# A change to a kernel

A Trainium2 kernel in Tile. Each change is traced through the code before it is run; then its result is given, and at the end why.

## The inputs

From the reference program:

~~~python
D_MODEL = 1024
BATCH = 1
SEQ = 256
DEPTH = 2
GRID_W = 64
EPS = 1e-6
NA_HEADS = 8
NA_HEAD_DIM = 64
NA_WIN_R = 8
NA_WIN_C = 16
NA_QCOLS = 16
NA_KCOLS = 2 * NA_WIN_C
GLA_HEADS = 4
GLA_DK = 64
GLA_DV = 128
GLA_GATE_RANK = 16
GLA_GATE_TAU = 16.0
GLA_CHUNK = 64
MLA_HEADS = 4
MLA_Q_RANK = 256
MLA_KV_RANK = 256
MLA_NOPE = 128
MLA_ROPE = 64
MLA_V = 128
MLA_QBLOCK = 128
ROPE_THETA = 10000.0
D_FF = 2816
N_BRANCH = 3
NA_W = NA_HEADS * NA_HEAD_DIM
GLA_QK_W = GLA_HEADS * GLA_DK
GLA_V_W = GLA_HEADS * GLA_DV
MLA_QK_HEAD = MLA_NOPE + MLA_ROPE
MLA_V_W = MLA_HEADS * MLA_V
IN_SPLITS = (NA_W, NA_W, NA_W,
             GLA_QK_W, GLA_QK_W, GLA_V_W, GLA_V_W, GLA_GATE_RANK, GLA_GATE_RANK,
             MLA_Q_RANK, MLA_KV_RANK, MLA_ROPE,
             N_BRANCH * D_MODEL)
D_IN = 6752
kernel_name = "hybrid_na_gla_mla_macaron_encoder"
~~~

The reference program's inputs, by name, type and shape:

~~~text
x: float32 [1, 256, 1024]
ffn1_norm: float32 [2, 1024]
ffn1_w1: float32 [2, 1024, 2816]
ffn1_w3: float32 [2, 1024, 2816]
ffn1_w2: float32 [2, 2816, 1024]
mix_norm: float32 [2, 1024]
w_in: float32 [2, 1024, 6752]
na_q_norm: float32 [2, 64]
na_k_norm: float32 [2, 64]
na_rpb: float32 [2, 8, 15, 31]
gla_gf_up: float32 [2, 16, 256]
gla_gf_bias: float32 [2, 256]
gla_gb_up: float32 [2, 16, 256]
gla_gb_bias: float32 [2, 256]
gla_out_norm: float32 [2, 128]
mla_cq_norm: float32 [2, 256]
mla_ckv_norm: float32 [2, 256]
mla_w_uq: float32 [2, 256, 768]
mla_w_ukv: float32 [2, 256, 1024]
mla_q_norm: float32 [2, 192]
mla_k_norm: float32 [2, 192]
w_br_na: float32 [2, 512, 1024]
w_br_gla: float32 [2, 512, 1024]
w_br_mla: float32 [2, 512, 1024]
w_out: float32 [2, 1024, 1024]
ffn2_norm: float32 [2, 1024]
ffn2_w1: float32 [2, 1024, 2816]
ffn2_w3: float32 [2, 1024, 2816]
ffn2_w2: float32 [2, 2816, 1024]
~~~

## The kernel

This version passes the check below. Parts that the changes do not touch are left out, as marked.

~~~python
import numpy as np
import concourse.bass as bass
import concourse.tile as tile
from concourse import mybir
F32 = mybir.dt.float32
F32R = mybir.dt.float32r
BF = mybir.dt.bfloat16
I32 = mybir.dt.int32
AF = mybir.ActivationFunctionType
ALU = mybir.AluOpType
AX = mybir.AxisListType
DEPTH = 2
D = 1024
SEQ = 256
DFF = 2816
NCH = DFF // 256
NB = DFF // 128
EPS = 1e-6
GATE0 = 416
GATEN = 408
SPLIT_AHEAD = 2
RAW_BUFS = 3
HL_BUFS = 4
S2_BUFS = 30
FIRST_W = 1
FIRST_R = 3
ROW = {}
_o = 0
for _n, _w in (("gn", 128), ("qn", 192), ("kn", 192), ("cq", 256), ("ckv", 256)):
    ROW[_n] = (_o, _o + _w)
    _o += _w
ROWN = _o
COL = {"naq": 0, "nak": 1, "gf": 2, "gb": 4}
COLN = 6
DIAG = ['x']
class Task:
    def __init__(self, gen, wait):
        self.gen, self.wait, self.done = gen, wait, False
def body(tc, T):
# ... lines 40 to 42 left out
    with ctx:
        ctx.enter_context(tc.manual_schedule())
        cst = ctx.enter_context(tc.tile_pool(name="cst", bufs=1))
        wp = ctx.enter_context(tc.tile_pool(name="wp", bufs=1))
        sp = ctx.enter_context(tc.tile_pool(name="sp", bufs=1))
        sm = ctx.enter_context(tc.tile_pool(name="sm", bufs=1))
        pp = ctx.enter_context(tc.tile_pool(name="pp", bufs=1, space=bass.MemoryType.PSUM))
        PE, ACT, DVE, POOL = nc.tensor, nc.scalar, nc.vector, nc.gpsimd
        def s2(shape=(128, 512), dt=F32):
            return sp.tile(list(shape), dt, name="s2", tag="s2", bufs=S2_BUFS)
        def small(n, dt=F32, tag="sm", bufs=24):
            return sm.tile([128, n], dt, name=tag, tag=tag, bufs=bufs)
        def bank(tag, bufs):
            return pp.tile([128, 512], F32, name=tag, tag=tag, bufs=bufs)
        acc_t = lambda: bank("acc", 4)
        tr_t = lambda: bank("ta", 4)
        at_t = lambda: bank("ta", 4)
        units = []
        for l in range(DEPTH):
            W = T["layers"][l]
            for c in range(NB):
                units.append((W["f1_w13"][c], 2048))
            for u in range(NCH):
                units.append((W["f1_w2"][u], 2048))
            def add(nm):
                for kh in range(2):
                    units.append((W["in_" + nm][kh], 2048))
# ... lines 70 to 95 left out
        NU = len(units)
        raws, hls = {}, {}
        st = {"dma": 0, "hi": 0, "lo": 0, "next": 0}
        def dma_to(i):
            while st["dma"] <= min(i, NU - 1):
                j = st["dma"]
                ap, F = units[j]
                r = wp.tile([128, 2048], F32, name="raw", tag="raw", bufs=RAW_BUFS)
                if j == 0:
                    for q in range(4):
                        nc.sync.dma_start(out=r[:, q * 512:q * 512 + 512], in_=ap[:, q * 512:q * 512 + 512])
                else:
                    nc.sync.dma_start(out=r[:, :F], in_=ap)
                raws[j] = r
                st["dma"] += 1
        def half(p):
            j, h = divmod(p, 2)
            F = units[j][1]
            return j, h, slice(h * F // 2, (h + 1) * F // 2)
        def emit_hi():
            j, h, sl = half(st["hi"])
            dma_to(j)
            if h == 0:
                hls[j] = wp.tile([128, 2, 2048], F32R, name="hl", tag="hl", bufs=HL_BUFS)
            ACT.activation(out=hls[j][:, 0, sl], in_=raws[j][:, sl], func=AF.Copy)
            st["hi"] += 1
        def emit_lo():
            j, h, sl = half(st["lo"])
            hl, r = hls[j], raws[j]
            DVE.tensor_tensor(out=hl[:, 1, sl], in0=r[:, sl], in1=hl[:, 0, sl].bitcast(F32), op=ALU.subtract)
            st["lo"] += 1
            if h == 1:
                del raws[j]
                dma_to(j + RAW_BUFS)
        def split_to(n):
            n = min(n, 2 * NU)
            while st["lo"] < n:
                if st["hi"] == st["lo"]:
                    emit_hi()
                emit_lo()
        def unit():
            i = st["next"]
            st["next"] += 1
            split_to(2 * i + 3)
            return hls[i]
        def fill():
            lim = 2 * min(st["next"] + SPLIT_AHEAD, NU)
            while st["lo"] < st["hi"]:
                emit_lo()
            for _ in range(2 if st["hi"] < lim - 1 else 1):
                if st["hi"] < lim:
                    emit_hi()
        tasks = []
        def step(tk):
            try:
                tk.wait = next(tk.gen) or 1
            except StopIteration:
                tk.done = True
                tasks.remove(tk)
        def tick(fill_last=False):
            if not fill_last:
                fill()
            for tk in list(tasks):
                if tk.done:
                    continue
                tk.wait -= 1
                if tk.wait <= 0:
                    step(tk)
            if fill_last:
                fill()
        def spawn(gen, wait=1):
            tk = Task(gen, wait)
            tasks.append(tk)
            return tk
        def finish(tk):
            if not tk.done and DIAG: DIAG.append((tk.gen.__name__, st['next']))
            while not tk.done:
                if DIAG: DIAG[-1]+=(1,)
                step(tk)
        x = cst.tile([128, 2, D], F32, name="x")
        idt = cst.tile([128, 128], F32, name="idt")
        xT = cst.tile([128, 2, 2, 8, 128], F32R, name="xT")
        gates = cst.tile([128, 2, 2048], F32, name="gates")
        rope = cst.tile([128, 2, 2, 64], F32, name="rope")
        scm = cst.tile([128, 512], F32, name="scm")
        am = cst.tile([128, 2, 128], I32, name="am")
        gcol = cst.tile([128, 8], F32, name="gcol")
        mhalf = cst.tile([128, 16], F32, name="mhalf")
        ones = cst.tile([128, 1], F32, name="ones")
        zT = cst.tile([32, 2, 128], F32, name="zT")
        def load_consts():
            nc.gpsimd.dma_start(out=rope, in_=T["rope"])
            nc.gpsimd.dma_start(out=scm, in_=T["scm"])
            nc.gpsimd.dma_start(out=am, in_=T["am"])
        def load_gain(ap):
            g = small(8, tag="gain", bufs=2)
            nc.gpsimd.dma_start(out=g, in_=ap)
            return g
        params = {}
        def load_params(l):
            W = T["layers"][l]
            row = sp.tile([128, ROWN], F32, name="row", tag="row", bufs=1)
            nc.gpsimd.dma_start(out=row, in_=W["row"].partition_broadcast(128))
            col = sp.tile([128, COLN], F32, name="col", tag="col", bufs=2)
            nc.gpsimd.dma_start(out=col, in_=W["col"])
            gup = sp.tile([32, 512], F32, name="gup", tag="gup", bufs=1)
            nc.gpsimd.dma_start(out=gup, in_=W["gup"])
            params[l] = (row, col, gup)
        def junk(n):
            return sp.tile([128, 1024], BF, name="junk", tag="junk", bufs=1)[:, :n]
        def rsqrt(ss, n, count, t=None):
            if t is None:
                DVE.tensor_scalar(ss[:, :n], ss[:, :n], 1.0 / count, EPS, op0=ALU.mult, op1=ALU.add)
            else:
                DVE.tensor_scalar(ss[:, :n], ss[:, :n], rs_sq[t, count], EPS, op0=ALU.mult, op1=ALU.add)
            r = small(n)
            POOL.tensor_tensor(out=r[:, :n], in0=ss[:, :n], in1=mhalf[:, :n], op=ALU.pow)
            if t is not None:
                DVE.tensor_scalar(r[:, :n], r[:, :n], rs_x[t], None, op0=ALU.mult)
            return r
        def split_bank(ps, hi, lo, n=512):
            ACT.activation(out=hi, in_=ps, func=AF.Copy)
            DVE.tensor_tensor(out=lo, in0=ps, in1=hi.bitcast(F32), op=ALU.subtract)
        rs_x = {}
        rs_sq, rs_b, ss_x = {}, {}, {}
        def xdst(t, h):
            return [xT[:, t, w, 4 * h:4 * h + 4, :].rearrange("p k n -> p (k n)") for w in range(2)]
# ... lines 223 to 243 left out
        def rs_task(t):
            ss = ss_x[t]
            DVE.tensor_tensor(out=ss[:, 0:1], in0=ss[:, 0:1], in1=ss[:, 1:2], op=ALU.add)
            r = rs_x[t] = small(1)
            DVE.tensor_scalar(ss[:, 1:2], ss[:, 0:1], 1.0 / D, EPS, op0=ALU.mult, op1=ALU.add)
            POOL.tensor_tensor(out=r, in0=ss[:, 1:2], in1=mhalf[:, 0:1], op=ALU.pow)
            yield 1
            for count in (64, 256):
                q = rs_sq[t, count] = small(1)
                DVE.tensor_scalar(q, r, r, 1.0 / count, op0=ALU.mult, op1=ALU.mult)
        def rs_ready():
            for t in range(2):
                finish(rs_tk[t])
        def rs_bcast():
            rs_ready()
            ps = tr_t()
            for t in range(2):
                PE.transpose(ps[:, t * 128:t * 128 + 128], rs_x[t].to_broadcast([128, 128]), idt)
            o = rs_b["x"] = sp.tile([128, 256], F32, name="rsb", tag="rsb", bufs=2)
            ACT.activation(out=o, in_=ps[:, :256], func=AF.Copy)
        def start_first():
            POOL.memset(mhalf, -0.5)
            POOL.memset(ones, 1.0)
            nc.gpsimd.dma_start(out=gcol, in_=T["gcol"])
            nc.gpsimd.dma_start(out=idt, in_=T["ident"])
            xr = [s2((128, 2, 256)) for _ in range(4)]
            for j in range(2):
                raws[j] = wp.tile([128, 2048], F32, name="raw", tag="raw", bufs=RAW_BUFS)
            for q in range(4):
                sl = slice(q * 512, q * 512 + 512)
                nc.sync.dma_start(out=xr[q], in_=T["xT"][:, 2 * q:2 * q + 2, :])
                nc.sync.dma_start(out=raws[0][:, sl], in_=units[0][0][:, sl])
            for p in range(2):
                sl = slice(p * 1024, p * 1024 + 1024)
                nc.sync.dma_start(out=raws[1][:, sl], in_=units[1][0][:, sl])
            st["dma"] = 2
            hl = hls[0] = wp.tile([128, 2, 2048], F32R, name="hl", tag="hl", bufs=HL_BUFS)
            st["hi"] = st["lo"] = 2
            dma_to(2)
            for t in range(2):
                nc.sync.dma_start(out=x[:, t, :], in_=T["x"][t * 128:(t + 1) * 128, :])
            def part(acc, hl, ks, b):
                o = acc[b][:, :256].rearrange("p (t n) -> p t n", t=2)
                for k in ks:
                    a = k * 256 + b * 128
                    mm(o, hl[:, 0, a:a + 128], xT[:, :, 0, k, :], k == 0, False)
                    mm(o, hl[:, 0, a:a + 128], xT[:, :, 1, k, :], False, False)
                    mm(o, hl[:, 1, a:a + 128], xT[:, :, 0, k, :], False, k == 7)
            accs = [[at_t(), at_t()], [acc_t(), acc_t()]]
            raw0 = raws[0]
            for q in range(4):
                sl = slice(q * 512, q * 512 + 512)
                ks = (2 * q, 2 * q + 1)
                for k in ks:
                    ACT.activation(out=xT[:, :, 0, k, :], in_=xr[q][:, k % 2, :].rearrange("p (t n) -> p t n", t=2),
                                   func=AF.Copy, scale=gcol[:, k:k + 1])
                ACT.activation(out=hl[:, 0, sl], in_=raw0[:, sl], func=AF.Copy)
                for k in ks:
                    DVE.scalar_tensor_tensor(out=xT[:, :, 1, k, :],
                                             in0=xr[q][:, k % 2, :].rearrange("p (t n) -> p t n", t=2),
                                             scalar=gcol[:, k:k + 1], in1=xT[:, :, 0, k, :].bitcast(F32),
                                             op0=ALU.mult, op1=ALU.subtract)
                DVE.tensor_tensor(out=hl[:, 1, sl], in0=raw0[:, sl], in1=hl[:, 0, sl].bitcast(F32), op=ALU.subtract)
                for b in range(2):
                    part(accs[0], hl, ks, b)
            st["next"] = 2
            for p in range(2):
                split_to(3 + p)
                for b in range(2):
                    part(accs[1], hls[1], range(4 * p, 4 * p + 4), b)
                if p == 0:
                    split_to(4)
            return accs
        def rs_first():
            yield FIRST_W
            for t in range(2):
                ss_x[t] = small(2)
                for h in range(2):
                    ACT.activation(out=junk(512), in_=x[:, t, h * 512:h * 512 + 512], func=AF.Square,
                                   accum_out=ss_x[t][:, h:h + 1])
            for t in range(2):
                rs_tk[t] = run(rs_task(t))
                step(rs_tk[t])
        def X(hl, k, t):
            return xT[:, t, hl, k, :]
        def mm(out, lhsT, rhs, start, stop):
            PE.matmul(out=out, lhsT=lhsT, rhs=rhs, start=start, stop=stop, skip_group_check=True)
        def burst(acc, lh, hl, ks, t, N, start, stop, k0=0):
            n = len(ks)
            for i, k in enumerate(ks):
                a, b = (i + k0) * N, (i + k0 + 1) * N
                mm(acc, lh(0, k, t), hl[:, 0, a:b], start and i == 0, False)
                mm(acc, lh(0, k, t), hl[:, 1, a:b], False, False)
                mm(acc, lh(1, k, t), hl[:, 0, a:b], False, stop and i == n - 1)
        def run(g):
            return spawn(g)
        def drain(f, t, acc):
            g = f(t, acc)
            if g is None:
                return None
            return run(g)
        def dense8(N, evac, pre=None, between=None):
            tks = []
            if pre is not None:
                ua, ub = unit(), unit()
                for t in range(2):
                    for h in range(2):
                        finish(pre[t, h])
                    acc = acc_t()
                    burst(acc[:, :N], X, ua, range(4), t, N, True, False)
                    tick(t == 0)
                    burst(acc[:, :N], X, ub, range(4, 8), t, N, False, True)
                    tks.append(drain(evac, t, acc))
                    tick()
                return tks
            accs = [acc_t(), acc_t()]
            for kh in range(2):
                u = unit()
                for t in range(2):
                    if kh == 0 and between:
                        between(t)
                    burst(accs[t][:, :N], X, u, range(4 * kh, 4 * kh + 4), t, N, kh == 0, kh == 1)
                    if kh:
                        tks.append(drain(evac, t, accs[t]))
                    tick()
            return tks
        def wide_out(first, lhs, nu, done):
            accs = {}
            hold = []
            for u in range(nu):
                hl = unit()
                if u >= nu - 2:
                    hold.append((u, hl))
                    continue
                for t in range(2):
# ... lines 379 to 392 left out
        def wide_burst(acc, lhs, u, hl, t, start, stop):
            for kk in range(2):
                s, e = start and kk == 0, stop and kk == 1
                for w in range(2):
                    for h in range(2):
                        mm(acc[h], lhs(0, u, kk, t), hl[:, w, kk * 1024 + h * 512:kk * 1024 + h * 512 + 512],
                           s and w == 0, False)
                for h in range(2):
                    mm(acc[h], lhs(1, u, kk, t), hl[:, 0, kk * 1024 + h * 512:kk * 1024 + h * 512 + 512], False, e)
        def ffn(norms, after, prefetch, first=None):
            uT = {}
            def tform(i, hl, t):
                acc = acc_t()
                burst(acc[:, :256], X, hl, range(8), t, 256, True, True)
                s = s2((128, 128))
                if not rs_tk[t].done and t not in rs_x:
                    step(rs_tk[t])
                ACT.activation(out=s, in_=acc[:, :128], func=AF.Silu, scale=rs_x[t])
                DVE.scalar_tensor_tensor(out=s, in0=acc[:, 128:256], scalar=rs_x[t], in1=s,
                                         op0=ALU.mult, op1=ALU.mult)
                return s
            def tr_task(us):
                ps = tr_t().rearrange("p (k t n) -> p k t n", k=2, t=2)
                for t in range(2):
                    for i in range(2):
                        PE.transpose(ps[:, i, t, :], us[i, t], idt)
                for i in range(2):
                    o = uT[i] = s2((128, 2, 256), F32R)
                    split_bank(ps[:, i].rearrange("p t n -> p (t n)"), o[:, 0, :], o[:, 1, :])
                return
                yield
# ... lines 424 to 438 left out
            def fform(i):
                hl = unit()
                acc = acc_t().rearrange("p (b n) -> p b n", b=2)
                for b in range(2):
                    o = acc[:, b, :].rearrange("p (t n) -> p t n", t=2)
                    for k in range(8):
                        a = k * 256 + b * 128
                        mm(o, hl[:, 0, a:a + 128], xT[:, :, 0, k, :], k == 0, False)
                        mm(o, hl[:, 0, a:a + 128], xT[:, :, 1, k, :], False, False)
                        mm(o, hl[:, 1, a:a + 128], xT[:, :, 0, k, :], False, k == 7)
                    if b == 0:
                        tick()
                if i == (FIRST_R if first is not None else 2):
                    if first is not None:
                        finish(rs1)
                    rs_bcast()
                    if first is not None:
                        for j in range(2):
                            drains[j] = run(fdrain(j, first[j][0][:, :256], first[j][1][:, :256]))
                        for j, a in held:
                            drains[j] = run(fdrain(j, a))
                if "x" in rs_b:
                    drains[i] = run(fdrain(i, acc))
                else:
                    held.append((i, acc))
                tick()
            us, drains, held = {}, {}, []
            if first is not None:
                rs1 = spawn(rs_first(), 1)
            if first is None:
                h2 = [unit(), unit()]
                for t in range(2):
                    finish(norms[t, 0])
                    finish(norms[t, 1])
                    for i in range(2):
                        us[i, t] = tform(i, h2[i], t)
                        tick(t == 0)
                utr = spawn(tr_task(us), 2)
            for i in range(2, NB):
                fform(i)
# ... lines 479 to 484 left out
            def lhs(hl, u, kk, t):
                if 2 * u + kk in drains:
                    finish(drains.pop(2 * u + kk))
                return uT[2 * u + kk][:, hl, t * 128:t * 128 + 128]
            def done(t, h, acc):
                sl = slice(h * 512, h * 512 + 512)
                DVE.scalar_tensor_tensor(out=x[:, t, sl], in0=acc, scalar=0.5, in1=x[:, t, sl],
                                         op0=ALU.mult, op1=ALU.add)
                after(t, h)
            wide_out(True, lhs, NCH, done)
        def mixer(l, norms, after, prefetch):
            W = T["layers"][l]
            row, col, gup = params.pop(l)
            R = {k: row[:, a:b] for k, (a, b) in ROW.items()}
# ... lines 499 to 502 left out
            def pow_(ss, n):
                r = small(n)
                POOL.tensor_tensor(out=r[:, :n], in0=ss[:, :n], in1=mhalf[:, :n], op=ALU.pow)
                return r
            def mean(ss, n, count, t=None):
                DVE.tensor_scalar(ss[:, :n], ss[:, :n], 1.0 / count if t is None else rs_sq[t, count], EPS,
                                  op0=ALU.mult, op1=ALU.add)
            def ev_gr(t, acc):
                s = sg[t] = s2()
                ACT.activation(out=s, in_=acc, func=AF.Silu, scale=rs_x[t])
                POOL.tensor_tensor(out=s.rearrange("p (h v) -> p h v", h=4),
                                   in0=s.rearrange("p (h v) -> p h v", h=4),
                                   in1=R["gn"][:, None, :].to_broadcast([128, 4, 128]), op=ALU.mult)
# ... lines 516 to 530 left out
            def c_task(deps):
                for d in deps:
                    finish(d)
                yield 1
                for j in range(2):
                    ps = tr_t().rearrange("p (k t n) -> p k t n", k=2, t=2)
                    for t in range(2):
                        for k in range(2):
                            PE.transpose(ps[:, k, t, :], cn[t][:, j * 256 + k * 128:j * 256 + k * 128 + 128], idt)
                    hi, lo = s2(dt=F32R), s2(dt=F32R)
                    split_bank(ps.rearrange("p k t n -> p (k t n)"), hi, lo)
                    cT[j] = (hi, lo)
                    yield 1
            def ev_r(t, acc):
                r = rl[t] = small(96, tag="rl", bufs=2)
                DVE.tensor_scalar(r, acc[:, :96], rs_x[t], None, op0=ALU.mult)
                ACT.activation(out=gates[:, t, :GATE0], in_=acc[:, 96:512], func=AF.Copy, scale=rs_x[t])
                ssr[t] = small(1)
                ACT.activation(out=junk(64), in_=r[:, :64], func=AF.Square, accum_out=ssr[t])
            def ev_g(g):
                def f(t, acc):
                    a = GATE0 + g * GATEN
                    ACT.activation(out=gates[:, t, a:a + GATEN], in_=acc[:, :GATEN], func=AF.Copy, scale=rs_x[t])
                return f
            def ev_nqk(nm):
                def f(t, acc):
                    sq = s2()
                    ACT.activation(out=sq, in_=acc, func=AF.Square)
                    ss = small(8)
                    DVE.tensor_reduce(out=ss, in_=sq.rearrange("p (h d) -> p h d", h=8), axis=AX.X, op=ALU.add)
                    mean(ss, 8, 64, t)
                    r = pow_(ss, 8)
                    yield 1
                    DVE.tensor_scalar(r, r, rs_x[t], None, op0=ALU.mult)
                    o = nqk[nm, t] = s2()
                    DVE.tensor_tensor(out=o.rearrange("p (h d) -> p h d", h=8),
                                      in0=acc.rearrange("p (h d) -> p h d", h=8),
                                      in1=r[:, :, None].to_broadcast([128, 8, 64]), op=ALU.mult)
                return f
            def ev_copy(dst):
                def f(t, acc):
                    dst[t] = s2()
                    ACT.activation(out=dst[t], in_=acc, func=AF.Copy, scale=rs_x[t])
                return f
            yT = {}
            def normalise(P, sums):
                rs = small(2)
                DVE.reciprocal(rs, sums)
                for t in range(2):
                    POOL.tensor_scalar(P[:, t, :], P[:, t, :], rs[:, t:t + 1], None, op0=ALU.mult)
            def p_trans(P, e):
                ps = tr_t().rearrange("p (b t n) -> p b t n", b=2, t=2)
                for t in range(2):
                    for b in range(2):
                        PE.transpose(ps[:, b, t, :], P[:, t, b * 128:b * 128 + 128], idt)
                o = s2((128, 2, 256))
                src = ps.rearrange("p b t n -> p b (t n)")
                if e:
                    ACT.activation(out=o, in_=src, func=AF.Copy)
                else:
                    DVE.tensor_copy(o, src)
                return o
            def ysplit(ps, key, j):
                hi, lo = s2(dt=F32R), s2(dt=F32R)
                split_bank(ps, hi, lo)
                yT[key, j] = (hi, lo)
            def four(src, base):
                ps = tr_t().rearrange("p (k t n) -> p k t n", k=2, t=2)
                for t in range(2):
                    for k in range(2):
                        a = base + k * 128
                        PE.transpose(ps[:, k, t, :], src[t][:, a:a + 128], idt)
                return ps.rearrange("p k t n -> p k (t n)")
            naT = {}
            def na_tr(nm, deps):
                for d in deps:
                    finish(d)
                yield 1
                for j in range(2):
                    ps = four([nqk[nm, 0], nqk[nm, 1]], j * 256)
                    o = naT[nm, j] = s2((128, 2, 256))
                    if nm == "q":
                        ACT.activation(out=o, in_=ps, func=AF.Copy, scale=gqk_na)
                    else:
                        DVE.tensor_copy(o, ps)
                    yield 1
            def na_chain(deps):
                for d in deps:
                    finish(d)
                bias = {}
                def bias_load(p):
                    if p < 4:
                        for h in (2 * p, 2 * p + 1):
                            bias[h] = s2((128, 2, 256))
                            nc.sync.dma_start(out=bias[h], in_=W["bias"][h])
                bias_load(0)
                yield 1
                Ps, PTs, sums = {}, {}, {}
                for i in range(4 + 2):
                    if i < 4:
                        bias_load(i + 1)
                        q, k = naT["q", i // 2], naT["k", i // 2]
                        ps = [at_t().rearrange("p (t n) -> p t n", t=2) for _ in range(2)]
                        for t in range(2):
                            for s in range(2):
                                r = slice(s * 64, s * 64 + 64)
                                mm(ps[s][:, t, :], q[r, i % 2, t * 128:t * 128 + 128], k[r, i % 2, :], True, True)
                        mx, sm_ = [], []
                        for s in range(2):
                            h = 2 * i + s
                            P = Ps[h] = s2((128, 2, 256))
                            m = small(2)
                            b = bias.pop(h)
                            for t in range(2):
                                DVE.tensor_tensor_reduce(out=P[:, t, :], in0=ps[s][:, t, :], in1=b[:, t, :], scale=1.0,
                                                         scalar=-3.0e38, op0=ALU.add, op1=ALU.max,
                                                         accum_out=m[:, t:t + 1])
                            DVE.tensor_scalar(m, m, -1.0, None, op0=ALU.mult)
                            mx.append(m)
                        for s in range(2):
                            h = 2 * i + s
                            sums[h] = small(2)
                            for t in range(2):
                                ACT.activation(out=Ps[h][:, t, :], in_=Ps[h][:, t, :], func=AF.Exp,
                                               bias=mx[s][:, t:t + 1], accum_out=sums[h][:, t:t + 1])
                    if i >= 2:
                        p = i - 2
                        ps = at_t()
                        for s in range(2):
                            h = 2 * p + s
                            PT = PTs.pop(h)
                            for b in range(2):
                                mm(ps[s * 64:s * 64 + 64, :256], nav[b][:, h * 64:h * 64 + 64], PT[:, b, :],
                                   b == 0, b == 1)
                        if p % 2 == 0:
                            yT["na", p // 2] = (s2(dt=F32R), s2(dt=F32R))
                        hi, lo = yT["na", p // 2]
                        sl = slice((p % 2) * 256, (p % 2) * 256 + 256)
                        split_bank(ps[:, :256], hi[:, sl], lo[:, sl])
                    yield 1
                    if i < 4:
                        for s in range(2):
                            normalise(Ps[2 * i + s], sums[2 * i + s])
                    if 1 <= i < 5:
                        for s in range(2):
                            h = 2 * (i - 1) + s
                            PTs[h] = p_trans(Ps.pop(h), s)
                    yield 1
            mq, mk, mv, mr = {}, {}, {}, {}
            def ev_uq(t, accs):
                ss = small(4)
                for h in range(4):
                    a = accs[h // 2]
                    ACT.activation(out=junk(192), in_=a[:, (h % 2) * 192:(h % 2) * 192 + 192], func=AF.Square,
                                   accum_out=ss[:, h:h + 1])
                mean(ss, 4, 192)
                r = pow_(ss, 4)
                yield 1
                mq[t] = s2()
                mr[t] = s2((128, 8, 64))
                for h in range(4):
                    a, o = accs[h // 2], (h % 2) * 192
                    DVE.scalar_tensor_tensor(out=mq[t][:, h * 128:h * 128 + 128], in0=a[:, o:o + 128],
                                             scalar=r[:, h:h + 1], in1=R["qn"][:, :128], op0=ALU.mult, op1=ALU.mult)
                    DVE.scalar_tensor_tensor(out=mr[t][:, h, :], in0=a[:, o + 128:o + 192],
                                             scalar=r[:, h:h + 1], in1=R["qn"][:, 128:], op0=ALU.mult, op1=ALU.mult)
            def ev_ukv(t, accs):
                ss = small(4)
                for h in range(4):
# ... lines 700 to 711 left out
                for h in range(4):
# ... lines 713 to 715 left out
                    DVE.scalar_tensor_tensor(out=mr[t][:, 4 + h, :], in0=rl[t][:, :64],
                                             scalar=r[:, h:h + 1], in1=R["kn"][:, 128:], op0=ALU.mult, op1=ALU.mult)
            def up_proj(j, N, ev, tks):
                hl = unit()
                def go(t):
                    accs = [at_t(), at_t()]
                    for c in range(2):
                        acc = accs[c]
                        for k in range(2):
                            a, b = k * 2 * N + c * N, k * 2 * N + c * N + N
                            xh = cT[j][0][:, k * 256 + t * 128:k * 256 + t * 128 + 128]
                            xl = cT[j][1][:, k * 256 + t * 128:k * 256 + t * 128 + 128]
                            mm(acc[:, :N], xh, hl[:, 0, a:b], k == 0, False)
                            mm(acc[:, :N], xh, hl[:, 1, a:b], False, False)
                            mm(acc[:, :N], xl, hl[:, 0, a:b], False, k == 1)
                    tks.append(drain(ev, t, accs))
                    tick()
                return go
            mT = {}
            def mla_chain(deps):
# ... lines 736 to 773 left out
                for i in range(2 + 2):
                    if i < 2:
# ... lines 776 to 789 left out
                        for s in range(2):
                            h = 2 * i + s
                            P = Ps[h] = s2((128, 2, 256))
# ... lines 793 to 796 left out
                    if i >= 2:
                        p = i - 2
                        ps = at_t().rearrange("p (k n) -> p k n", k=2)
                        for s in range(2):
                            h = 2 * p + s
                            PT = PTs.pop(h)
# ... lines 803 to 865 left out
            def gla_chain(deps):
# ... lines 867 to 899 left out
                S = {}
# ... lines 901 to 960 left out
                yield 1
            m_tk = dense8(512, ev_m, norms)
            c_tk = spawn(c_task(m_tk), 1)
            dense8(512, ev_gr)
            rs_bcast()
            dense8(512, ev_r)
            prefetch()
            finish(c_tk)
            u_tk = []
            dense8(512, ev_copy(nav), between=up_proj(0, 384, ev_uq, u_tk))
            nq = dense8(512, ev_nqk("q"))
            q_tk = spawn(na_tr("q", nq), 1)
            dense8(512, ev_copy(gvt), between=up_proj(1, 512, ev_ukv, u_tk))
            mla_tk = spawn(mla_chain(u_tk), 1)
            nk = dense8(512, ev_nqk("k"))
            k_tk = spawn(na_tr("k", nk), 1)
            gl_tk = spawn(gla_gates(), 2)
            for j, nm in enumerate(("q", "k")):
                hl = unit()
# ... lines 980 to 998 left out
            def sig_task():
                for q in range(4):
                    for t in range(2):
                        sl = slice(q * 512, q * 512 + 512)
                        ACT.activation(out=gates[:, t, sl], in_=gates[:, t, sl], func=AF.Sigmoid)
                        yield 1
            sig_tk = spawn(sig_task())
            late = {}
            def ev_late(h):
                def f(t, acc):
                    late[h, t] = s2()
                    ACT.activation(out=late[h, t], in_=acc, func=AF.Sigmoid, scale=rs_x[t])
                return f
# ... lines 1012 to 1036 left out
            def mix_task(h, t):
                m = mixed.pop((h, t))
                ps = tr_t()
                for k in range(4):
                    PE.transpose(ps[:, k * 128:k * 128 + 128], m[:, k * 128:k * 128 + 128], idt)
                split_bank(ps, *xdst(t, h))
                return
                yield
# ... lines 1045 to 1050 left out
            def lhs(hl, u, kk, t):
                finish(mt[u // 2, t])
                return X(hl, 2 * u + kk, t)
            def done(t, h, acc):
                sl = slice(h * 512, h * 512 + 512)
                DVE.tensor_tensor(out=x[:, t, sl], in0=acc, in1=x[:, t, sl], op=ALU.add)
                after(t, h)
            wide_out(True, lhs, 4, done)
        def spawner(ap, into, params_of=None):
            G = []
            def f(t, h):
                into[t, h] = spawn(norm_task(t, h, G[0]), 1)
            def prefetch():
                G.append(load_gain(ap))
                if params_of is not None:
                    load_params(params_of)
            return f, prefetch
        first = start_first()
        n = None
        for l in range(DEPTH):
            W = T["layers"][l]
# ... lines 1072 to 1077 left out
            else:
                def out(t, h):
                    sl = slice(h * 512, h * 512 + 512)
                    nc.sync.dma_start(out=T["out"][t * 128:(t + 1) * 128, sl], in_=x[:, t, sl])
                ffn(n2, out, lambda: None)
def _tok(a):
    return np.ascontiguousarray(a)
def _k4(w):
    n = w.shape[1]
    return _tok(w.reshape(2, 4, 128, n).transpose(0, 2, 1, 3).reshape(2, 128, 4 * n))
def _kt(w, kk):
    k, n = w.shape
    return _tok(w.reshape(k // (128 * kk), kk, 128, n).transpose(0, 2, 1, 3).reshape(k // (128 * kk), 128, kk * n))
def _rel_index():
    W, R = 64, SEQ // 64
    tok = np.arange(SEQ)
    r, c = tok // W, tok % W
    c0 = np.clip(c - 8, 0, W - 16)
    ok = (c[None, :] >= c0[:, None]) & (c[None, :] < c0[:, None] + 16)
    dr = r[None, :] - r[:, None] + 7
    dc = np.clip(c[None, :] - c[:, None] + 15, 0, 30)
    return dr, dc, ok
def _rope():
    half = 32
    import jax
    import jax.numpy as jnp
    with jax.default_device(jax.devices("cpu")[0]):
        inv = 10000.0 ** (-jnp.arange(half, dtype=jnp.float32) / half)
        ang = jnp.arange(SEQ, dtype=jnp.float32)[:, None] * inv[None, :]
        cos, sin = np.asarray(jnp.cos(ang)), np.asarray(jnp.sin(ang))
    a = np.stack([np.concatenate([cos, cos], 1), np.concatenate([-sin, sin], 1)], 1)
    return _tok(a.reshape(2, 128, 2, 64).transpose(1, 0, 2, 3)).astype(np.float32)
def layout(inp):
    A = {}
# ... lines 1112 to 1122 left out
    dr, dc, ok = _rel_index()
    for l in range(DEPTH):
# ... lines 1125 to 1155 left out
        A[p + "row"] = np.concatenate([inp["gla_out_norm"][l], inp["mla_q_norm"][l], inp["mla_k_norm"][l],
                                       inp["mla_cq_norm"][l], inp["mla_ckv_norm"][l]])
        col = np.zeros((128, COLN), np.float32)
        col[:, 0] = np.tile(inp["na_q_norm"][l], 2)
        col[:, 1] = np.tile(inp["na_k_norm"][l], 2)
        col[:, 2:4] = inp["gla_gf_bias"][l].reshape(2, 128).T
        col[:, 4:6] = inp["gla_gb_bias"][l].reshape(2, 128).T
        A[p + "col"] = col
        gup = np.zeros((32, 512), np.float32)
        gup[:16, :256] = inp["gla_gf_up"][l]
        gup[16:, 256:] = inp["gla_gb_up"][l]
        A[p + "gup"] = gup
        b = np.where(ok[None], inp["na_rpb"][l][:, dr, dc], np.float32(-1e30)).astype(np.float32)
        A[p + "bias"] = _tok(b.reshape(8, 2, 128, 256).transpose(0, 2, 1, 3))
    return A
_OUTS = [((1, SEQ, D), "float32")]
def kernel(**inputs):
    import concourse.bacc as _bacc
    from concourse.bass_utils import run_bass_kernel_spmd as _run
    arrays = layout({k: np.asarray(v) for k, v in inputs.items()})
    nc = _bacc.Bacc("TRN2", target_bir_lowering=False, num_devices=1)
    T = {"layers": [{} for _ in range(DEPTH)]}
    for name, a in arrays.items():
        ap = nc.dram_tensor("in_" + name, a.shape, mybir.dt.from_np(a.dtype), kind="ExternalInput").ap()
        if name[0] == "l" and name[2] == "_":
            T["layers"][int(name[1])][name[3:]] = ap
        else:
            T[name] = ap
    T["out"] = nc.dram_tensor("out_x", (SEQ, D), F32, kind="ExternalOutput").ap()
    with tile.TileContext(nc) as tc:
        body(tc, T)
    print(DIAG)
    r = _run(nc, [{"in_" + k: v for k, v in arrays.items()}], core_ids=[0])
    return r.results[0]["out_x"].reshape(1, SEQ, D)
~~~

## The check

Each version is built for the chip and then run in the instruction-level simulator with its race detector on. The run must end, and the outputs must be finite and agree with the reference within bounds. A version can fail by a data race, a semaphore race, a deadlock, NaN or inf, wrong values, a read of memory that it has not written, or a refusal by the build. The simulator fills memory that was never written with NaN and refuses most reads of bytes that still belong to an earlier tile. Tile gives a tile its slot at its first write; tiles of one tag take their slots in the order in which the code first writes them, while other ready work may be reordered; a deadlock over slots is found when the kernel is built.

## Change 1, to the kernel above

~~~diff
--- before.py
+++ after.py
@@ -23,7 +23,7 @@
 HL_BUFS = 4
 S2_BUFS = 30
 FIRST_W = 1
-FIRST_R = 3
+FIRST_R = 2
 ROW = {}
 _o = 0
 for _n, _w in (("gn", 128), ("qn", 192), ("kn", 192), ("cq", 256), ("ckv", 256)):
@@ -261,10 +261,20 @@
                 PE.transpose(ps[:, t * 128:t * 128 + 128], rs_x[t].to_broadcast([128, 128]), idt)
             o = rs_b["x"] = sp.tile([128, 256], F32, name="rsb", tag="rsb", bufs=2)
             ACT.activation(out=o, in_=ps[:, :256], func=AF.Copy)
+        def rs_cols():
+            ps = tr_t()
+            for g in range(2):
+                rows = rs_b["x"].rearrange("p (r c) -> p c r", r=4)[:, g * 32:g * 32 + 32, :]
+                PE.matmul(out=ps[:, g:g + 1], lhsT=rows, rhs=idt[:, :1], start=True, stop=True,
+                          skip_group_check=True)
+            o = small(2)
+            DVE.tensor_copy(o, ps[:, :2])
+            return o
         def start_first():
             POOL.memset(mhalf, -0.5)
             POOL.memset(ones, 1.0)
-            nc.gpsimd.dma_start(out=gcol, in_=T["gcol"])
+            ACT.activation(out=junk(1), in_=ones, func=AF.Copy)
+            nc.scalar.dma_start(out=gcol, in_=T["gcol"])
             nc.gpsimd.dma_start(out=idt, in_=T["ident"])
             xr = [s2((128, 2, 256)) for _ in range(4)]
             for j in range(2):
@@ -313,9 +323,7 @@
                     part(accs[1], hls[1], range(4 * p, 4 * p + 4), b)
                 if p == 0:
                     split_to(4)
-            return accs
-        def rs_first():
-            yield FIRST_W
+            split_to(6)
             for t in range(2):
                 ss_x[t] = small(2)
                 for h in range(2):
@@ -324,6 +332,7 @@
             for t in range(2):
                 rs_tk[t] = run(rs_task(t))
                 step(rs_tk[t])
+            return accs
         def X(hl, k, t):
             return xT[:, t, hl, k, :]
         def mm(out, lhsT, rhs, start, stop):
@@ -342,7 +351,10 @@
             if g is None:
                 return None
             return run(g)
-        def dense8(N, evac, pre=None, between=None):
+        def XG(hl, k, g):
+            cols = xT[:, :, hl, k, :].rearrange("p t (r c) -> p c t r", r=2)
+            return cols[:, g * 32:g * 32 + 32]
+        def dense8(N, evac, pre=None, between=None, lh=X):
             tks = []
             if pre is not None:
                 ua, ub = unit(), unit()
@@ -362,7 +374,7 @@
                 for t in range(2):
                     if kh == 0 and between:
                         between(t)
-                    burst(accs[t][:, :N], X, u, range(4 * kh, 4 * kh + 4), t, N, kh == 0, kh == 1)
+                    burst(accs[t][:, :N], lh, u, range(4 * kh, 4 * kh + 4), t, N, kh == 0, kh == 1)
                     if kh:
                         tks.append(drain(evac, t, accs[t]))
                     tick()
@@ -449,8 +461,6 @@
                     if b == 0:
                         tick()
                 if i == (FIRST_R if first is not None else 2):
-                    if first is not None:
-                        finish(rs1)
                     rs_bcast()
                     if first is not None:
                         for j in range(2):
@@ -463,8 +473,6 @@
                     held.append((i, acc))
                 tick()
             us, drains, held = {}, {}, []
-            if first is not None:
-                rs1 = spawn(rs_first(), 1)
             if first is None:
                 h2 = [unit(), unit()]
                 for t in range(2):
@@ -572,6 +580,15 @@
                     dst[t] = s2()
                     ACT.activation(out=dst[t], in_=acc, func=AF.Copy, scale=rs_x[t])
                 return f
+            def ev_v(rsp):
+                def f(g, acc):
+                    o, b = nav[3 * g], nav[1 + g] = s2(), s2()
+                    ACT.activation(out=o, in_=acc, func=AF.Copy, scale=rsp[:, g:g + 1])
+                    POOL.tensor_copy(b, o)
+                    if g == 1:
+                        POOL.tensor_copy(nav[1][:32, :], o[:32, :])
+                        POOL.tensor_copy(b[96:, :], nav[0][96:, :])
+                return f
             yT = {}
             def normalise(P, sums):
                 rs = small(2)
@@ -612,7 +629,8 @@
                     if nm == "q":
                         ACT.activation(out=o, in_=ps, func=AF.Copy, scale=gqk_na)
                     else:
-                        DVE.tensor_copy(o, ps)
+                        DVE.tensor_copy(o.rearrange("p k (c r) -> p k r c", r=4),
+                                        ps.rearrange("p k (r c) -> p k r c", r=4))
                     yield 1
             def na_chain(deps):
                 for d in deps:
@@ -620,48 +638,51 @@
                 bias = {}
                 def bias_load(p):
                     if p < 4:
-                        for h in (2 * p, 2 * p + 1):
-                            bias[h] = s2((128, 2, 256))
-                            nc.sync.dma_start(out=bias[h], in_=W["bias"][h])
+                        bias[p] = s2((128, 2, 2, 128))
+                        nc.sync.dma_start(out=bias[p], in_=W["bias"][p])
                 bias_load(0)
                 yield 1
                 Ps, PTs, sums = {}, {}, {}
+                bands = {0: ((0, 0, 128),), 1: ((0, 128, 32), (32, 32, 96)),
+                         2: ((0, 128, 96), (96, 96, 32)), 3: ((0, 128, 128),)}
                 for i in range(4 + 2):
                     if i < 4:
                         bias_load(i + 1)
                         q, k = naT["q", i // 2], naT["k", i // 2]
-                        ps = [at_t().rearrange("p (t n) -> p t n", t=2) for _ in range(2)]
-                        for t in range(2):
+                        ps = [at_t()[:, :256].rearrange("p (g n) -> p g n", g=2) for _ in range(2)]
+                        for g in range(2):
                             for s in range(2):
                                 r = slice(s * 64, s * 64 + 64)
-                                mm(ps[s][:, t, :], q[r, i % 2, t * 128:t * 128 + 128], k[r, i % 2, :], True, True)
-                        mx, sm_ = [], []
+                                for jj in range(2):
+                                    j = 2 * g + jj
+                                    qj = q[r, i % 2, :].rearrange("p (r c) -> p r c", r=4)[:, :, 16 * j:16 * j + 16]
+                                    for at, a, n in bands[j]:
+                                        mm(ps[s][jj * 64:jj * 64 + 64, g, at:at + n], qj, k[r, i % 2, a:a + n], True, True)
+                        m, sm_ = small(4), small(4)
+                        P = s2((128, 2, 2, 128))
+                        Ps[i], sums[i] = P, sm_
+                        b = bias.pop(i)
                         for s in range(2):
-                            h = 2 * i + s
-                            P = Ps[h] = s2((128, 2, 256))
-                            m = small(2)
-                            b = bias.pop(h)
-                            for t in range(2):
-                                DVE.tensor_tensor_reduce(out=P[:, t, :], in0=ps[s][:, t, :], in1=b[:, t, :], scale=1.0,
-                                                         scalar=-3.0e38, op0=ALU.add, op1=ALU.max,
-                                                         accum_out=m[:, t:t + 1])
-                            DVE.tensor_scalar(m, m, -1.0, None, op0=ALU.mult)
-                            mx.append(m)
+                            for g in range(2):
+                                DVE.tensor_tensor_reduce(out=P[:, s, g, :], in0=ps[s][:, g, :], in1=b[:, s, g, :],
+                                                         scale=1.0, scalar=-3.0e38, op0=ALU.add, op1=ALU.max,
+                                                         accum_out=m[:, 2 * s + g:2 * s + g + 1])
+                        DVE.tensor_scalar(m, m, -1.0, None, op0=ALU.mult)
                         for s in range(2):
-                            h = 2 * i + s
-                            sums[h] = small(2)
-                            for t in range(2):
-                                ACT.activation(out=Ps[h][:, t, :], in_=Ps[h][:, t, :], func=AF.Exp,
-                                               bias=mx[s][:, t:t + 1], accum_out=sums[h][:, t:t + 1])
+                            for g in range(2):
+                                e = slice(2 * s + g, 2 * s + g + 1)
+                                ACT.activation(out=P[:, s, g, :], in_=P[:, s, g, :], func=AF.Exp,
+                                               bias=m[:, e], accum_out=sm_[:, e])
                     if i >= 2:
                         p = i - 2
                         ps = at_t()
-                        for s in range(2):
-                            h = 2 * p + s
-                            PT = PTs.pop(h)
-                            for b in range(2):
-                                mm(ps[s * 64:s * 64 + 64, :256], nav[b][:, h * 64:h * 64 + 64], PT[:, b, :],
-                                   b == 0, b == 1)
+                        PT = PTs.pop(p)
+                        for j in range(4):
+                            for s in range(2):
+                                h = 2 * p + s
+                                o = ps[s * 64:s * 64 + 64, :256].rearrange("p (r c) -> p r c", r=4)
+                                mm(o[:, :, 16 * j:16 * j + 16], nav[j][:, h * 64:h * 64 + 64],
+                                   PT[:, s, j // 2, (j % 2) * 64:(j % 2) * 64 + 64], True, True)
                         if p % 2 == 0:
                             yT["na", p // 2] = (s2(dt=F32R), s2(dt=F32R))
                         hi, lo = yT["na", p // 2]
@@ -669,12 +690,21 @@
                         split_bank(ps[:, :256], hi[:, sl], lo[:, sl])
                     yield 1
                     if i < 4:
+                        rs = small(4)
+                        DVE.reciprocal(rs, sums[i])
+                        P4 = Ps[i].rearrange("p s g n -> p (s g) n")
+                        DVE.tensor_tensor(out=P4, in0=P4, in1=rs[:, :, None].to_broadcast([128, 4, 128]), op=ALU.mult)
+                    if 1 <= i < 5:
+                        P = Ps.pop(i - 1)
+                        ps = tr_t().rearrange("p (s g n) -> p s g n", s=2, g=2)
                         for s in range(2):
-                            normalise(Ps[2 * i + s], sums[2 * i + s])
-                    if 1 <= i < 5:
-                        for s in range(2):
-                            h = 2 * (i - 1) + s
-                            PTs[h] = p_trans(Ps.pop(h), s)
+                            for g in range(2):
+                                PE.transpose(ps[:, s, g, :], P[:, s, g, :], idt)
+                        PT = PTs[i - 1] = s2((128, 2, 2, 128))
+                        if i % 2:
+                            ACT.activation(out=PT, in_=ps, func=AF.Copy)
+                        else:
+                            DVE.tensor_copy(PT, ps)
                     yield 1
             mq, mk, mv, mr = {}, {}, {}, {}
             def ev_uq(t, accs):
@@ -963,11 +993,12 @@
             c_tk = spawn(c_task(m_tk), 1)
             dense8(512, ev_gr)
             rs_bcast()
+            rsp = rs_cols()
             dense8(512, ev_r)
             prefetch()
             finish(c_tk)
             u_tk = []
-            dense8(512, ev_copy(nav), between=up_proj(0, 384, ev_uq, u_tk))
+            dense8(512, ev_v(rsp), between=up_proj(0, 384, ev_uq, u_tk), lh=XG)
             nq = dense8(512, ev_nqk("q"))
             q_tk = spawn(na_tr("q", nq), 1)
             dense8(512, ev_copy(gvt), between=up_proj(1, 512, ev_ukv, u_tk))
@@ -1089,13 +1120,14 @@
     k, n = w.shape
     return _tok(w.reshape(k // (128 * kk), kk, 128, n).transpose(0, 2, 1, 3).reshape(k // (128 * kk), 128, kk * n))
 def _rel_index():
-    W, R = 64, SEQ // 64
-    tok = np.arange(SEQ)
-    r, c = tok // W, tok % W
-    c0 = np.clip(c - 8, 0, W - 16)
-    ok = (c[None, :] >= c0[:, None]) & (c[None, :] < c0[:, None] + 16)
-    dr = r[None, :] - r[:, None] + 7
-    dc = np.clip(c[None, :] - c[:, None] + 15, 0, 30)
+    j, q, p = np.arange(4)[:, None, None], np.arange(64)[:, None], np.arange(128)
+    r, c = q // 16, 16 * j + q % 16
+    k0 = np.clip(16 * j - 8, 0, 32)
+    kr, kc = p % 4, k0 + (p // 4 - k0) % 32
+    c0 = np.clip(c - 8, 0, 48)
+    ok = (kc >= c0) & (kc < c0 + 16)
+    dr = np.broadcast_to(kr - r + 7, ok.shape)
+    dc = np.clip(kc - c + 15, 0, 30)
     return dr, dc, ok
 def _rope():
     half = 32
@@ -1166,7 +1198,7 @@
         gup[16:, 256:] = inp["gla_gb_up"][l]
         A[p + "gup"] = gup
         b = np.where(ok[None], inp["na_rpb"][l][:, dr, dc], np.float32(-1e30)).astype(np.float32)
-        A[p + "bias"] = _tok(b.reshape(8, 2, 128, 256).transpose(0, 2, 1, 3))
+        A[p + "bias"] = _tok(b.reshape(4, 2, 2, 128, 128).transpose(0, 3, 1, 2, 4))
     return A
 _OUTS = [((1, SEQ, D), "float32")]
 def kernel(**inputs):
~~~

### Trace

1. Hunks in diff order.
   - `FIRST_R` goes from 3 to 2.
   - New `rs_cols`: one `ta` bank, two matmuls of N=1, one `sm` tile.
   - `start_first`: a Copy of `ones` into `junk(1)` on ScalarE; the `gcol` load moves to the ScalarE queue; `split_to(6)` and the statistics of `x` move in, and `rs_first` goes.
   - `XG` and `lh=X` in `dense8`: a permuted stationary operand.
   - `fform`/`ffn`: `rs1` and its `finish` go.
   - `ev_v`: four `nav` tiles of tag `s2` instead of two.
   - `na_tr`: the k copy permutes its columns.
   - `na_chain`: one bias, P and PT tile per head pair; scores by bands; PV by column block j.
   - The mixer calls `rs_cols`, `ev_v(rsp)` and `lh=XG`.
   - `_rel_index` and the bias layout change to `[4,128,2,2,128]`.

2. Start of the kernel. `POOL.memset(ones, 1.0)` precedes `ACT.activation(out=junk(1), in_=ones...)` in the code, so the read has a writer and Tile orders it. A bf16 SBUF output is legal. `nc.scalar.dma_start` is a plain load, which the Trainium skill's DMA page allows from ACT. The multiplies by `gcol[:, k:k + 1]` depend on it as before.

3. Does `split_to(6)` outrun the rings? After the p loop `st["lo"]` is 4, and the last `emit_lo` for unit 1 called `dma_to(4)`. Unit 2 is split in two halves: `hls[2]` is the third of 4 `hl` slots. Its second half deletes `raws[2]` and calls `dma_to(5)`, after unit 2's last read is written. On the sync queue `x` is loaded before raw 3, so ScalarE's Square of `x` does not depend on a later raw slot. This closes.

4. Is the statistic ready at `i == 2`? `start_first` fills `ss_x`, makes `rs_tk[t]` and steps each task once, which writes `rs_x[t]`. `rs_bcast` calls `rs_ready`, which runs `finish(rs_tk[t])`, so `rs_sq` is written too. `run` is defined below `start_first` but before the call `first = start_first()`. PSUM at that moment: `first` holds two `ta` and two `acc`, `fform(2)` takes a third `acc`, `rs_bcast` a third `ta`. `held` is empty at i=2, and `fform(2)` then drains itself since `"x" in rs_b`. No reader is left of `rs1`.

5. `rs_cols`. The transposes in `rs_bcast` give every partition of `rs_b["x"]` the 256 values by token. `rows` is `[128, 32, 4]`, so column m=4c+r picks token r*64+32g+c. The right side `idt[:, :1]` is 1 in partition 0 only, so output m is the rs of that token, in column g. Two starts in one bank: the Trainium skill's PSUM page says `first_mm` clears bits and not data, and neither result is accumulated on. The read `ps[:, :2]` covers written columns only.

6. `XG`. `"p t (r c) -> p c t r"` with r=2 has c=64; the slice `g*32:g*32+32` gives 32*2*2=128 stationary columns in order 4c+2t+r. This equals the order of step 5, with row 2t+r. The operand has three free dims with steps 1, 2048 and 64 elements, and partitions come from dim 0. `acc` is `[128, 512]`. So `acc` row m of g is key 128g+m, and `scale=rsp[:, g:g + 1]` matches row by row.

7. `ev_v`. The chained assignment gives g=0: `nav[0]`, `nav[1]`; g=1: `nav[3]`, `nav[2]`. After the copies `nav[1]` holds keys 128..159 on partitions 0..31 and 32..127 above; `nav[2]` holds 128..223 on 0..95 and 96..127 on 96..127. GpSimd operands are all SBUF and start at 0 or 96. The partial overwrites use the same partitions in source and destination, and so stay within each core's own share; Tile orders the rewrite. The dict that `nav` should be is made in omitted lines; integers 0 to 3 as keys are assumed to fit there.

8. Bands against keys. The k copy sends token r*64+c to column 4c+r. For j=1, k0=8, `((0,128,32),(32,32,96))` places keys 128..159 at 0 and 32..127 at 32: exactly `nav[1]`. For j=2, k0=24, 128..223 lie at 0 and 96..127 at 96: `nav[2]`. j=0 and j=3 take 0..127 and 128..255. `kc = k0 + (p // 4 - k0) % 32` at j=1, p=0 gives 8+24=32, key 128: agrees. At j=2, p=96: 24+0=24, key 96: agrees. At j=3, p=0: 32, agrees.

9. Does each window fit its band? j=1: columns 16..31 have windows 8..38 within 8..39. j=2: 24..54 within 24..55. j=3: 40..63 within 32..63. j=0: 0..22 within 0..31. `kr - r + 7` uses all four rows, as the old mask did. Shapes broadcast to (4,64,128); `reshape(4, 2, 2, 128, 128)` splits head=2p+s, j=2g+jj, and row jj*64+q. This matches `P[:, s, g, :]`.

10. Score matmuls. Each writes 64 partitions at 0 or 64; contraction partitions 0..63 or 64..127 go to `ps[0]` or `ps[1]`, separate banks, so no two row tiles share a bank. `qj` is `[64, 4, 16]`, 64 columns in order r*16+c, as `_rel_index` has it. Each band start rewrites disjoint columns, with nothing accumulating. All 128 columns of both halves are written before `tensor_tensor_reduce`, whose only PSUM input is `ps[s][:, g, :]`.

11. Softmax and PV, i=0..5. Exp and sums are at i, normalising in the first following slot, transposing of pair i-1 at i (1..4), PV of pair i-2 at i (2..5). PT of pair 0 is written at i=1 and read at i=2; pair 3 at i=4 and i=5. `m` and `sm_` have all four columns written before reading. PV: `o[:, :, 16 * j:16 * j + 16]` is `[64, 4, 16]` and the right side 64 columns, both 64 elements in order r,c. After j=3 all 256 columns are written before `split_bank`. Is a three-dim output with a flat right side accepted? Element counts agree; the Trainium skill does not say that the shapes must.

12. Slots. `nav` adds two `s2` tiles for its life; each pair now takes one bias, one P and one PT instead of two. The tightest point of the 30 lies partly in omitted `mla_chain` and `gla_chain` lines, so no total is formed. `small` gains `rsp`, while each pair drops from six to three. `rs_x` already lives across the whole mixer, so one more long-lived tile alone does not close the 24 slots. `yT`, `mla_chain`'s `normalise` and `p_trans` stay defined.

13. Weighing. No printed line gives a wrong index, an unwritten read or an unordered access. The remaining risks are the extra pair of `nav` tiles in the `s2` ring and the builder's view of the permuted stationary and unequal-rank PV operands. The riskiest new access is `nav[j]` against wrapped key positions, closed by the two partition copies in `ev_v` agreeing with `bands` and `kc`. The forecast is a pass.

Verdict before the run: it passes the check (chance of passing: 77 in 100).

### Result

The version was refused by the build.

~~~text
AssertionError: matmul: the stationary operand (lhsT) lowers to [[256, 128], [1, 32], [64, 4]], which must be a [K, M] pattern with exactly one free dimension (got 3 dims including the partition dim); slice or rearrange lhsT so its free dims merge (the compiler back end: "RHS AP can only have one free dimension")
  line 1218, in kernel: body(tc, T)
  line 1105, in body: mixer(l, nm, *spawner(W["g2"], n2))
  line 996, in mixer: rsp = rs_cols()
  line 268, in rs_cols: PE.matmul(out=ps[:, g:g + 1], lhsT=rows, rhs=idt[:, :1], start=True, stop=True,
~~~

## Why change 1 failed

Another version passed the same check. Against the failing version (the hunks that bear on the fault; 3 others are left out):

~~~diff
--- before.py
+++ after.py
@@ -261,15 +261,6 @@
                 PE.transpose(ps[:, t * 128:t * 128 + 128], rs_x[t].to_broadcast([128, 128]), idt)
             o = rs_b["x"] = sp.tile([128, 256], F32, name="rsb", tag="rsb", bufs=2)
             ACT.activation(out=o, in_=ps[:, :256], func=AF.Copy)
-        def rs_cols():
-            ps = tr_t()
-            for g in range(2):
-                rows = rs_b["x"].rearrange("p (r c) -> p c r", r=4)[:, g * 32:g * 32 + 32, :]
-                PE.matmul(out=ps[:, g:g + 1], lhsT=rows, rhs=idt[:, :1], start=True, stop=True,
-                          skip_group_check=True)
-            o = small(2)
-            DVE.tensor_copy(o, ps[:, :2])
-            return o
         def start_first():
             POOL.memset(mhalf, -0.5)
             POOL.memset(ones, 1.0)
@@ -351,10 +342,7 @@
             if g is None:
                 return None
             return run(g)
-        def XG(hl, k, g):
-            cols = xT[:, :, hl, k, :].rearrange("p t (r c) -> p c t r", r=2)
-            return cols[:, g * 32:g * 32 + 32]
-        def dense8(N, evac, pre=None, between=None, lh=X):
+        def dense8(N, evac, pre=None, between=None):
             tks = []
             if pre is not None:
                 ua, ub = unit(), unit()
@@ -374,7 +362,7 @@
                 for t in range(2):
                     if kh == 0 and between:
                         between(t)
-                    burst(accs[t][:, :N], lh, u, range(4 * kh, 4 * kh + 4), t, N, kh == 0, kh == 1)
+                    burst(accs[t][:, :N], X, u, range(4 * kh, 4 * kh + 4), t, N, kh == 0, kh == 1)
                     if kh:
                         tks.append(drain(evac, t, accs[t]))
                     tick()
@@ -580,15 +568,16 @@
                     dst[t] = s2()
                     ACT.activation(out=dst[t], in_=acc, func=AF.Copy, scale=rs_x[t])
                 return f
-            def ev_v(rsp):
-                def f(g, acc):
-                    o, b = nav[3 * g], nav[1 + g] = s2(), s2()
-                    ACT.activation(out=o, in_=acc, func=AF.Copy, scale=rsp[:, g:g + 1])
-                    POOL.tensor_copy(b, o)
-                    if g == 1:
-                        POOL.tensor_copy(nav[1][:32, :], o[:32, :])
-                        POOL.tensor_copy(b[96:, :], nav[0][96:, :])
-                return f
+            def ev_v(t, acc):
+                v = s2()
+                ACT.activation(out=v, in_=acc, func=AF.Copy, scale=rs_x[t])
+                for j in range(4):
+                    if t == 0:
+                        nav[j] = s2()
+                    k0 = min(max(16 * j - 8, 0), 32)
+                    for r in range(2):
+                        nc.scalar.dma_start(out=nav[j][64 * t + 32 * r:64 * t + 32 * r + 32, :],
+                                            in_=v[64 * r + k0:64 * r + k0 + 32, :])
             yT = {}
             def normalise(P, sums):
                 rs = small(2)
@@ -627,10 +616,10 @@
                     ps = four([nqk[nm, 0], nqk[nm, 1]], j * 256)
                     o = naT[nm, j] = s2((128, 2, 256))
                     if nm == "q":
-                        ACT.activation(out=o, in_=ps, func=AF.Copy, scale=gqk_na)
+                        ACT.activation(out=o.rearrange("p k (c r) -> p k r c", r=4),
+                                       in_=ps.rearrange("p k (r c) -> p k r c", r=4), func=AF.Copy, scale=gqk_na)
                     else:
-                        DVE.tensor_copy(o.rearrange("p k (c r) -> p k r c", r=4),
-                                        ps.rearrange("p k (r c) -> p k r c", r=4))
+                        DVE.tensor_copy(o, ps)
                     yield 1
             def na_chain(deps):
                 for d in deps:
@@ -655,9 +642,10 @@
                                 r = slice(s * 64, s * 64 + 64)
                                 for jj in range(2):
                                     j = 2 * g + jj
-                                    qj = q[r, i % 2, :].rearrange("p (r c) -> p r c", r=4)[:, :, 16 * j:16 * j + 16]
-                                    for at, a, n in bands[j]:
-                                        mm(ps[s][jj * 64:jj * 64 + 64, g, at:at + n], qj, k[r, i % 2, a:a + n], True, True)
+                                    k0 = min(max(16 * j - 8, 0), 32)
+                                    kj = k[r, i % 2, :].rearrange("p (r c) -> p r c", r=4)[:, :, k0:k0 + 32]
+                                    o = ps[s][jj * 64:jj * 64 + 64, g, :].rearrange("p (r c) -> p r c", r=4)
+                                    mm(o, q[r, i % 2, j * 64:j * 64 + 64], kj, True, True)
                         m, sm_ = small(4), small(4)
                         P = s2((128, 2, 2, 128))
                         Ps[i], sums[i] = P, sm_
@@ -993,12 +981,11 @@
             c_tk = spawn(c_task(m_tk), 1)
             dense8(512, ev_gr)
             rs_bcast()
-            rsp = rs_cols()
             dense8(512, ev_r)
             prefetch()
             finish(c_tk)
             u_tk = []
-            dense8(512, ev_v(rsp), between=up_proj(0, 384, ev_uq, u_tk), lh=XG)
+            dense8(512, ev_v, between=up_proj(0, 384, ev_uq, u_tk))
             nq = dense8(512, ev_nqk("q"))
             q_tk = spawn(na_tr("q", nq), 1)
             dense8(512, ev_copy(gvt), between=up_proj(1, 512, ev_ukv, u_tk))
~~~

The message names `PE.matmul(out=ps[:, g:g + 1], lhsT=rows, ...)` in `rs_cols`. `rows` is `rs_b["x"].rearrange("p (r c) -> p c r", r=4)[:, g * 32:g * 32 + 32, :]`: over a 256-wide row, c has step 1 and count 32, then r has step 64 and count 4. That is the printed `[[256, 128], [1, 32], [64, 4]]`. The two free dims would merge only if c stepped 256, that is 4 times 64, so they stay separate. The deciding rule comes from the message: the stationary operand must be a [K, M] pattern with exactly one free dimension.

The mixer calls `rs_cols` before `dense8(512, ev_v(rsp), ..., lh=XG)`, so the build stopped there. By the same rule `XG` (steps 1, 2048, 64) and `qj` (steps 64 and 1, counts 4 and 16) likely fail next; not run.

The repair cures it: `rs_cols` and its call go, `burst` returns to `X`, V is reordered by DMA into `nav[j]`, and `na_tr` permutes q as it is copied, so `q[r, i % 2, j * 64:j * 64 + 64]` is flat. The multi-dim `kj` is the moving operand, which passed.

On a chip. The build refuses this version, so no program exists and nothing reaches a chip.

The trace in hindsight. Step 5 went wrong: it derived "column m=4c+r" for `rows` and tested only values and banks, never whether the pattern is legal as a stationary operand. Step 6 wrote "The operand has three free dims with steps 1, 2048 and 64 elements" and let it pass; step 10 did the same with `qj` as `[64, 4, 16]`. The printed code hinted at the difference: `X` returns a flat `xT[:, t, hl, k, :]`, and the flat `hl[:, 0, a:a + 128]` is stationary while the two-dim `xT[:, :, 0, k, :]` is only ever moving. Step 13 listed the permuted stationary operand as a risk but did not test it.

Step 7 is also false in saying that the Pool copies stay within each core's own share. Cores count from the operand's start, so `b[96:, :]` begins at core 0, while `POOL.tensor_copy(b, o)` wrote those partitions with cores 6 and 7. Step 7 left it to Tile to order the rewrite; not run. The passing version has no such copies.

To carry over. When a change permutes a matmul's stationary operand with `rearrange`, write out its lowered steps and counts and check that all free dims merge into one. A multi-dim pattern accepted as the moving operand does not show that it is legal as `lhsT`.
